# A change to a kernel

A Trainium2 kernel in raw Bass. Each change is traced through the code before it is run; then its result is given, and at the end why.

## The inputs

From the reference program:

~~~python
D_MODEL = 1024
BATCH = 1
SEQ = 256
DEPTH = 2
GRID_W = 64
CTX_LEN = 256
N_MIXERS = 2
N_HEADS = 16
N_KV_HEADS = 4
HEAD_DIM = 64
GROUP = N_HEADS // N_KV_HEADS
Q_WIDTH = N_HEADS * HEAD_DIM
KV_WIDTH = N_KV_HEADS * HEAD_DIM
WINDOW = 128
BLOCK = 128
SPAN = BLOCK + 2 * WINDOW
ROPE_BASE = 10000.0
AXIS_DIM = HEAD_DIM // 2
FOURIER_GROUPS = 4
FOURIER_GROUP_CH = D_MODEL // FOURIER_GROUPS
D_FF = 2816
N_MOD = 9
LN_EPS = 1e-5
ALPHA = (2.0 * DEPTH) ** 0.25
BETA = (8.0 * DEPTH) ** -0.25
NEG_INF = -1e30
N_ATTN_LAYERS = (DEPTH + N_MIXERS - 1) // N_MIXERS
N_FOURIER_LAYERS = (DEPTH + N_MIXERS - 2) // N_MIXERS
CHUNK = GRID_W
N_EVEN = (DEPTH + 1) // 2
N_ODD = DEPTH // 2
EPS = 1e-6
GDN_HEADS = 4
GDN_DK = 128
GDN_DV = 128
GDN_QK = GDN_HEADS * GDN_DK
GDN_V = GDN_HEADS * GDN_DV
SHORT_CONV = 3
GLA_HEADS = 4
GLA_DK = 64
GLA_DV = 128
GLA_QK = GLA_HEADS * GLA_DK
GLA_V = GLA_HEADS * GLA_DV
GLA_GATE_RANK = 16
GLA_GATE_TAU = 16.0
AB_WIDTH = sum(AB_SIZES)
HY_ORDER = 2
def setup_inputs(seed=0):
    out = dict(first_inputs(seed))
    for name, value in second_inputs(seed + 1).items():
        if name != "x":
            out[name + "_2"] = value
    return out
def setup_inputs(seed=0):
    import zlib
    import numpy as np
    out = dict(_drawn_inputs(seed))
    spreads = {}
    factors = {'mod_b': 3.771,
     'attn_bqkv': 8.0,
     'attn_sink': 8.0,
     'c_ctx_2': 3.108,
     'norm1_w_2': 7.355,
     'norm2_w_2': 7.185,
     'gdn_norm_w_2': 8.0,
     'gla_gate_b_2': 8.0,
     'gla_norm_w_2': 8.0,
     'hy_pos_b1_2': 8.0,
     'hy_pos_b2_2': 8.0,
     'hy_pos_b3_2': 7.248,
     'hy_freq_2': 8.0,
     'final_norm_w_2': 2.817}
    for name, (base, spread) in spreads.items():
        noise = np.random.default_rng([zlib.crc32(name.encode()), seed]).standard_normal(out[name].shape)
        drawn = base * np.exp(spread * noise) if base else spread * noise
        out[name] = jnp.asarray(drawn.astype(out[name].dtype))
    for name, factor in factors.items():
        out[name] = (out[name] * factor).astype(out[name].dtype)
    return out
~~~

## The kernel

This version passes the check below. Parts that the changes do not touch are left out, as marked.

~~~python
import math
import numpy as np
import concourse.bass as bass
from concourse import mybir
from contextlib import ExitStack, contextmanager
F32 = mybir.dt.float32
F32R = mybir.dt.float32r
U32 = mybir.dt.uint32
ALU = mybir.AluOpType
ACT = mybir.ActivationFunctionType
AX = mybir.AxisListType
P = 128
D = 1024
DT = D // P
T = 256
TT = T // P
# ... lines 17 to 19 left out
CH = 2048
NSLOT = 6
NH, NKV, HD = 16, 4, 64
# ... lines 23 to 25 left out
CK = 64
class Counter:
    def __init__(self, sem):
        self.sem, self.base, self.pending = sem, 0, 0
# ... lines 30 to 40 left out
class Core:
# ... lines 42 to 47 left out
        self.wbuf = self.sb("weight_ring", [P, NSLOT, CH])
        self.loaded = [self.counter(f"weights_loaded_{s}") for s in range(NSLOT)]
        self.used = self.counter("weights_used")
        self.banks = ctx.enter_context(nc.psum_tensor("banks", [P, 8, 512], F32))
        self.ps = [self.banks[:, b, :] for b in range(8)]
    def sb(self, name, shape, dt=F32):
        return self.ctx.enter_context(self.nc.sbuf_tensor(name, shape, dt))
# ... lines 55 to 64 left out
    def acc(self, j):
        return self.ps[j // 2][:, (j % 2) * T:(j % 2) * T + T]
    def take(self, name, n):
        return Mark(self.counter(name), n)
# ... lines 69 to 75 left out
    def weight(self, eng, g):
        eng.wait_ge(self.loaded[g % NSLOT].sem, 16 * (g // NSLOT + 1))
        return self.wbuf[:, g % NSLOT, :]
# ... lines 79 to 81 left out
        first = self.taken
# ... lines 83 to 92 left out
        self.sem, self.base, self.pending = counter.sem, counter.base, 0
# ... lines 94 to 96 left out
        self.m, self.after = m, after
# ... lines 98 to 106 left out
S = 3
class Tail:
    def __init__(self, core, kind, x, gate, gate_factor, s, modulation=None, affine=None, out=None, rows=None,
                 store=None, late=False, spread=None, signals=4, context=None):
        self.context = context
        if context is not None:
            context.stage()
        self.core, self.kind, self.x, self.s = core, kind, x, s
        self.gate, self.gate_factor, self.modulation, self.affine, self.out = gate, gate_factor, modulation, affine, out
        self.rows, self.store, self.late, self.spread_row = rows, store, late, spread
# ... lines 117 to 121 left out
        take = core.take
# ... lines 123 to 135 left out
            sp.dma_start(self.s["rows"][:, r, :], src).then_inc(self.rows_loaded.sem, 16)
# ... lines 137 to 143 left out
        core = self.core
# ... lines 145 to 174 left out
        core = self.core
# ... lines 176 to 202 left out
        core, nc, s = self.core, self.core.nc, self.s
# ... lines 204 to 228 left out
        core, nc, s = self.core, self.core.nc, self.s
# ... lines 230 to 236 left out
        core, nc, s = self.core, self.core.nc, self.s
# ... lines 238 to 246 left out
    def dve_reciprocal(self, dve, t, n, centre, step):
        nc, s = self.core.nc, self.s
        dve.wait_ge(self.root_ready.sem, self.root_ready.base + n)
        last = nc.vector.reciprocal(s["rstd"][:, t:t + 1], s["root"][:, t:t + 1])
        if centre:
            step(last)
            last = nc.vector.scalar_tensor_tensor(s["nmr"][:, t:t + 1], s["mv"][:, t, 0:1], -1.0, s["rstd"][:, t:t + 1],
                                                  ALU.mult, ALU.mult)
        last.then_inc(self.rstd_ready.sem, 1)
    def dve_variance(self, dve, t, centre, step):
        nc, s = self.core.nc, self.s
        last = nc.vector.bn_aggr(s["mv"][:, t, :], s["stats"][:, t, :, :])
# ... lines 259 to 263 left out
    def dve(self, dve, first_of=None):
        core, nc, s, x = self.core, self.core.nc, self.s, self.x
# ... lines 266 to 269 left out
        for n, (t, half) in enumerate(self.order):
# ... lines 271 to 273 left out
            signal, count = self.ready[n]
# ... lines 275 to 292 left out
                    step(nc.vector.tensor_tensor(x[:, u, :], x[:, u, :], s["rows"][:, 0, :], ALU.mult))
                    step(nc.vector.tensor_tensor(x[:, u, :], x[:, u, :], s["rows"][:, 1, :], ALU.add))
# ... lines 295 to 309 left out
                                                   s["rows"][:, 0, sl], ALU.mult, ALU.mult).then_inc(self.unit_dve.sem, 1)
# ... lines 311 to 322 left out
        self.core, self.x, self.rows = core, x, rows
        loaded = core.counter("tail_rows_loaded")
        self.loaded, self.count = loaded, loaded.base
        self.steps = core.take("x_refreshed", 2)
    def dve(self, dve, r):
        nc, row = self.core.nc, self.rows[:, r, :].unsqueeze(1).broadcast_to([P, TT, D])
        if r == 0:
            dve.wait_ge(self.loaded.sem, self.count)
        else:
            dve.wait_ge(self.steps.sem, self.steps.base + 1)
        nc.vector.tensor_tensor(self.x[:, :, :], self.x[:, :, :], row, ALU.mult if r == 0 else ALU.add)\
            .then_inc(self.steps.sem, 1)
    def done(self, eng):
        eng.wait_ge(self.steps.sem, self.steps.base + 2)
class FeedForward:
    def __init__(self, core, h, f, tail, sides=None, refresh=None, modulate=None, vector=None, before=None,
                 opening=None):
        self.opening = opening
        self.core, self.h, self.f, self.tail, self.sides, self.refresh = core, h, f, tail, sides, refresh
        self.modulate, self.vector, self.before = modulate, vector, before
        self.slots = Slots(sides["m"], sides["after"]) if sides else Slots(0, [])
        self.first = core.begin(self.slots.total())
        take = core.take
        self.split_hi, self.multiplied = take("ffn_weights_hi", 3 * PAIRS), take("ffn_multiplied", 3 * PAIRS - 1)
        self.h_hi, self.h_lo, self.first_lo = take("ffn_h_hi", DT), take("ffn_h_lo", DT), take("ffn_first_lo", 1)
# ... lines 348 to 353 left out
        core, at = self.core, self.slots.place
# ... lines 355 to 362 left out
    def pe(self, pe, nxt=None):
        core, nc, f, tail, at = self.core, self.core.nc, self.f, self.tail, self.slots.place
        wsplit, hs, hids = f["wsplit"], f["hs"], f["hids"]
        used, first = core.used, self.first
# ... lines 367 to 440 left out
    def act_first(self, act):
        core = self.core
# ... lines 443 to 446 left out
        raw = core.weight(act, self.first)
        core.nc.scalar.copy(self.f["wsplit"][:, 0, 0, :], raw).then_inc(self.split_hi.sem, 1)
# ... lines 449 to 451 left out
    def dve_first(self, dve):
        core, wsplit = self.core, self.f["wsplit"]
# ... lines 454 to 459 left out
    def act_h(self, act, k):
# ... lines 461 to 464 left out
        self.core.nc.scalar.copy(self.f["hs"][:, k, 0, :], self.h[:, k, :]).then_inc(self.h_hi.sem, 1)
    def dve_h(self, dve, k):
        hs = self.f["hs"]
        dve.wait_ge(self.h_hi.sem, self.h_hi.base + k + 1)
# ... lines 469 to 472 left out
        self.core.nc.vector.tensor_tensor(hs[:, k, 1, :], self.h[:, k, :], hs[:, k, 0, :].bitcast(F32), ALU.subtract)\
            .then_inc(self.h_lo.sem, 1)
    def act(self, act, nxt=None):
        core, nc, f, tail, at = self.core, self.core.nc, self.f, self.tail, self.slots.place
        wsplit, hids, sg, mul = f["wsplit"], f["hids"], f["silu"], f["product"]
        before, multiplied = self.before, self.multiplied
        def hidden_hi(q):
            act.wait_ge(self.gated.sem, self.gated.base + q + 1)
            nc.scalar.copy(hids[:, (q // 2) % 2, q % 2, 0, :], mul[:, q % 2, :]).then_inc(self.hid_hi.sem, 1)
# ... lines 482 to 498 left out
        for c in range(1, 3 * PAIRS):
# ... lines 500 to 504 left out
            raw = core.weight(act, self.first + at(c))
# ... lines 506 to 514 left out
            nc.scalar.copy(wsplit[:, c % S, 0, :], raw).then_inc(self.split_hi.sem, 1)
# ... lines 516 to 536 left out
    def dve(self, dve, nxt=None):
        core, nc, f, tail, at, used = self.core, self.core.nc, self.f, self.tail, self.slots.place, self.core.used
        wsplit, hids, sg, mul = f["wsplit"], f["hids"], f["silu"], f["product"]
        before, slots, sides = self.before, self.slots, self.sides
# ... lines 541 to 551 left out
        def modulation_rows(n):
            raw = core.weight(dve, self.first + slots.side(n))
# ... lines 554 to 566 left out
        def modulate(part):
            src, dst, scale, shift = self.modulate
            if part == 0:
                late = self.opening.late_loaded
                dve.wait_ge(late.sem, late.base + 16 * len(self.opening.later))
# ... lines 572 to 593 left out
        for c in range(1, 3 * PAIRS):
# ... lines 595 to 600 left out
            nc.vector.tensor_tensor(wsplit[:, c % S, 1, :], core.wbuf[:, (self.first + at(c)) % NSLOT, :],
                                    wsplit[:, c % S, 0, :].bitcast(F32), ALU.subtract).then_inc(used.sem, 2 if c == 1 else 1)
# ... lines 603 to 625 left out
class Linear:
    def __init__(self, core, h, f, tail):
        self.core, self.h, self.f, self.tail = core, h, f, tail
        self.first = core.begin(4)
        take, y = core.take, tail.y_ready
        tail.order = [(0, 0), (1, 0), (0, 1), (1, 1)]
        tail.ready = [(y, y.base + 1), (core.used, self.first + 2), (y, y.base + 2), (core.used, self.first + 4)]
        self.h_hi, self.h_lo = take("ffn_h_hi", DT), take("ffn_h_lo", DT)
        self.w_hi, self.w_lo = take("ffn_weights_hi", 3), take("linear_weights_lo", 3)
# ... lines 635 to 637 left out
    def pe(self, pe, nxt=None):
        core, nc, h, tail, wsplit, hs = self.core, self.core.nc, self.h, self.tail, self.f["wsplit"], self.f["hs"]
# ... lines 640 to 645 left out
        def split(tt, c):
            pe.wait_ge(self.w_lo.sem, self.w_lo.base + c)
            w = wsplit[:, c - 1, :, :]
            for i in range(4):
                k = 4 * (c % 2) + i
                pe.wait_ge(self.h_lo.sem, self.h_lo.base + (k + 4) % DT + 1)
# ... lines 652 to 667 left out
    def act(self, act, nxt=None):
        core, nc, wsplit, hs = self.core, self.core.nc, self.f["wsplit"], self.f["hs"]
        def h_hi(k):
            nc.scalar.copy(hs[:, k, 0, :], self.h[:, k, :]).then_inc(self.h_hi.sem, 1)
        def w_hi(c):
            raw = core.weight(act, self.first + c)
            nc.scalar.copy(wsplit[:, c - 1, 0, :], raw).then_inc(self.w_hi.sem, 1)
# ... lines 675 to 687 left out
    def dve(self, dve, nxt=None):
        core, nc, wsplit, hs = self.core, self.core.nc, self.f["wsplit"], self.f["hs"]
        def h_lo(k):
            dve.wait_ge(self.h_hi.sem, self.h_hi.base + (k + 4) % DT + 1)
            nc.vector.tensor_tensor(hs[:, k, 1, :], self.h[:, k, :], hs[:, k, 0, :].bitcast(F32), ALU.subtract)\
                .then_inc(self.h_lo.sem, 1)
        def w_lo(c):
            dve.wait_ge(self.w_hi.sem, self.w_hi.base + c)
            nc.vector.tensor_tensor(wsplit[:, c - 1, 1, :], core.wbuf[:, (self.first + c) % NSLOT, :],
                                    wsplit[:, c - 1, 0, :].bitcast(F32), ALU.subtract).then_inc(self.w_lo.sem, 1)
        self.tail.dve_column(dve)
        for k in range(4, DT):
            h_lo(k)
        w_lo(1)
        for k in range(4):
            h_lo(k)
        w_lo(2), w_lo(3)
        self.tail.dve_coefficients(dve)
        if nxt is not None:
            nxt.tail.dve_column(dve)
        self.tail.dve(dve, nxt)
        if nxt is None:
            self.tail.dve_out(dve, 5), self.tail.dve_out(dve, 7)
def run(core, a, b=None, c=None):
# ... lines 712 to 740 left out
def linear_tiles(core, pe, w, h, outs):
    for j, out in enumerate(outs):
        for k in range(DT):
            last = core.nc.tensor.matmul(out, w[:, k * 2 * P + j * P:k * 2 * P + j * P + P], h[:, k, :],
                                         start=(k == 0), stop=(k == DT - 1))
    return last
class Opening:
    def __init__(self, core, cpad, c_cols, bias, mod, partial, h, scale_1, vectors, now, soon, later):
        self.core, self.cpad, self.c_cols, self.bias, self.mod, self.partial = core, cpad, c_cols, bias, mod, partial
        self.h, self.scale_1, self.vectors, self.now, self.soon, self.later = h, scale_1, vectors, now, soon, later
        self.n = core.plan[0]
        self.first = core.begin(self.n)
        take = core.take
# ... lines 754 to 760 left out
        core = self.core
# ... lines 762 to 772 left out
        core, nc, n = self.core, self.core.nc, self.n
# ... lines 774 to 794 left out
    def act(self, act, nxt=None):
        core, nc = self.core, self.core.nc
# ... lines 797 to 800 left out
        for c in range(self.n):
# ... lines 802 to 804 left out
            nc.scalar.copy(self.partial[:, c % 2, :], core.ps[4 + c % 2][:, 0:2 * P]).then_inc(self.copied.sem, 1)
# ... lines 806 to 811 left out
    def dve(self, dve, nxt=None):
        core, nc, n = self.core, self.core.nc, self.n
        nc.vector.memset(self.cpad, 0.0).then_inc(self.cleared.sem, 1)
        dve.wait_ge(self.inputs.sem, self.inputs.base + 16 * len(self.now))
        dve.wait_ge(self.turned.sem, self.turned.base + n)
        nc.vector.tensor_tensor(self.mod[:, 0:2 * n, :], core.ps[7][:, 0:4 * n].rearrange("p (m i) -> p m i", i=2),
                                self.bias[:, 0:2 * n].unsqueeze(2).broadcast_to([P, 2 * n, 2]), ALU.add)\
            .then_inc(self.steps.sem, 1)
        dve.wait_ge(self.steps.sem, self.steps.base + 1)
        nc.vector.tensor_scalar(self.scale_1, self.mod[:, DT:2 * DT, 1], 1.0, None, ALU.add).then_inc(self.steps.sem, 1)
        dve.wait_ge(self.steps.sem, self.steps.base + 2)
        dve.wait_ge(self.h_loaded.sem, self.h_loaded.base + 16)
        for k in range(0, DT, 2):
            nc.vector.tensor_scalar(self.h[:, k, :], self.h[:, k, :], self.scale_1[:, k:k + 1], self.mod[:, k:k + 1, 1],
                                    ALU.mult, ALU.add).then_inc(self.h_dve.sem, 1)
        nxt.dve_first(dve)
# ... lines 828 to 830 left out
class ContextNorm:
    def __init__(self, core, rows, out, scale, shift, factor, s):
        self.core, self.rows, self.out, self.scale, self.shift, self.factor, self.s = core, rows, out, scale, shift, factor, s
# ... lines 834 to 851 left out
        last.then_inc(self.var_ready.sem, 1)
# ... lines 853 to 864 stand in the diff
                .then_inc(self.unit_done.sem, 1)
# ... lines 866 to 869 left out
        core = self.core
# ... lines 871 to 878 left out
        core = self.core
# ... lines 880 to 885 left out
def attention(core, h, hc, out, a, refresh):
    nc, used = core.nc, core.used
    q, kk, v, sm, pt, st = a["q"], a["k"], a["v"], a["sm"], a["pt"], a["stat"]
    first = core.taken
    take = core.take
    pairs = [(t, b) for t in range(DT) for b in range(TT)]
    N = len(pairs)
    ctx_done, biased, turned, roped = take("attn_ctx_projected", 2), take("attn_biased", 7), take("attn_rotated", 5), take("attn_roped", 15)
    scores_ready, max_ready, exp_done = take("scores_ready", N), take("attn_max", N), take("attn_exp", N)
# ... lines 895 to 900 stand in the diff
    ropes = [(kk[:, 0, :, :], 4)] + [(q[:, 2 * c:2 * c + 2, :], c) for c in range(4)]
    with core.block() as block:
        @block.sync
        def _(sp):
# ... lines 905 to 910 stand in the diff
                nc.tensor.matmul(core.ps[bank][:, :], a["swap"][:, :], flat(x), start=True, stop=True).then_inc(turned.sem, 1)
# ... lines 912 to 946 left out
                last.then_inc(pv_done.sem, 1)
# ... lines 948 to 959 stand in the diff
# ... lines 960 to 971 left out
        def _(dve):
# ... lines 973 to 982 left out
            def queries(c):
                dve.wait_ge(used.sem, used.base + Q + c + 1)
                for t in (2 * c, 2 * c + 1):
                    last = nc.vector.tensor_scalar(q[:, t, :], core.acc(t), bq[:, t:t + 1], HD ** -0.5, ALU.add, ALU.mult)
                last.then_inc(biased.sem, 1)
            def top(p):
# ... lines 989 to 994 left out
                step(nc.vector.scalar_tensor_tensor(s[:, 1, :], s[:, 0, :], -1.0, a["less_sink"][:, head:head + 5:4],
                                                    ALU.mult, ALU.min))
                nc.vector.tensor_tensor(s[:, 2, :], s[:, 1, :], a["less_sink"][:, head:head + 5:4], ALU.subtract)\
                    .then_inc(max_ready.sem, 1)
            def normalize(p):
# ... lines 1000 to 1003 left out
# ... lines 1004 to 1010 stand in the diff
                for t in range(2):
# ... lines 1012 to 1025 stand in the diff
            rope(3)
# ... lines 1027 to 1034 left out
        def _(act):
            def copy_out(t):
                act.wait_ge(pv_done.sem, pv_done.base + 2 * t + 2)
                nc.scalar.copy(out[:, t, :], core.ps[4 + t % 2][:, 0:T]).then_inc(o_copied.sem, 1)
            def turn_back(p):
                act.wait_ge(p_turned.sem, p_turned.base + p + 1)
# ... lines 1041 to 1046 stand in the diff
                if p >= 4:
# ... lines 1048 to 1055 left out
                        copy_out((p - 3) // 2)
# ... lines 1057 to 1062 stand in the diff
    f_ready, f_copied = core.counter("fourier_out_ready"), core.counter("fourier_out_copied")
    G = D // 256
    with core.block() as block:
        @block.tensor
        def _(pe):
            def features(g):
                for t in range(TT):
                    if g >= 2:
                        pe.wait_ge(uv_copied.sem, uv_copied.base + 2 * (g - 2) + t + 1)
                    for k in range(2):
                        last = nc.tensor.matmul(core.ps[2 * (g % 2) + t][:, :], h[:, 2 * g + k, t * P:t * P + P],
                                                cs[:, k, 0:2, :].rearrange("p a n -> p (a n)"),
                                                start=(k == 0), stop=(k == 1))
                    last.then_inc(uv_ready.sem, 1)
# ... lines 1077 to 1089 left out
            features(0)
            for g in range(G):
# ... lines 1092 to 1101 stand in the diff
                nc.scalar.copy(uv[:, g % 2, t, :, :].rearrange("p a n -> p (a n)"), core.ps[2 * (g % 2) + t][:, :])\
                    .then_inc(uv_copied.sem, 1)
            context.act_unit(act)
        @block.vector
# ... lines 1106 to 1117 stand in the diff
HALVES = (0, CK)
RECURRENT = 29568
# ... lines 1120 to 1125 left out
def conv_tiles(core, dve, b, step, convd, slot, tiles):
    nc, w, raw = core.nc, core.col("ab_conv"), b["raw"]
# ... lines 1128 to 1140 left out
def project_tokens(core, pe, bank, w, src):
    for t in range(TT):
        for k in range(DT):
            last = core.nc.tensor.matmul(core.ps[bank][:, t * T:t * T + T], src[:, k, t * P:t * P + P],
                                         w[:, k * T:k * T + T], start=(k == 0), stop=(k == DT - 1))
    return last
def ab_gla(core, h, hc, b, loads, gate_loads):
    nc, used = core.nc, core.used
    first = core.taken
    take = core.take
# ... lines 1151 to 1163 left out
    with core.block() as block:
# ... lines 1165 to 1173 left out
        def _(pe):
# ... lines 1175 to 1180 left out
            def both(c, project):
                w = core.weight(pe, first + c)
                project(core, pe, ring(), w, hc).then_inc(ctx_ready.sem, 1)
                project(core, pe, ring(), w, h).then_inc(used.sem, 1)
            def rows(n):
                if n >= 2:
                    pe.wait_ge(ex_s.sem, ex_s.base + JOB_AT[n - 1])
                    pe.wait_ge(gl_s.sem, gl_s.base + 2 * n - 2)
                for d in range(2):
                    for hd in range(NG):
                        last = nc.tensor.matmul(row_bank(n, d)[:, hd * P:hd * P + P],
                                                g[:, n, 4 * d + hd:4 * d + hd + 1].broadcast_to([P, P]), b["tri"][:, d, :],
                                                start=True, stop=True)
                    last.then_inc(row_s.sem, 1)
            w = core.weight(pe, first + LK)
            project_features(core, pe, ring(), w, hc).then_inc(ctx_ready.sem, 1)
# ... lines 1197 to 1230 left out
            project_tokens(core, pe, ring(), w, hc).then_inc(ctx_ready.sem, 1)
            rows(2)
            project_tokens(core, pe, ring(), w, h).then_inc(used.sem, 1)
            rows(3)
        @block.scalar
        def _(act):
# ... lines 1237 to 1239 left out
            def out(dst, src, signal, count):
                act.wait_ge(signal.sem, signal.base + count)
                bank = RING[n[0] % 4]
                nc.scalar.copy(dst, src(bank)).then_inc(evac.sem, 1)
# ... lines 1244 to 1267 left out
            raw = lambda slot: b["raw"][:, 2 * slot:2 * slot + 2, 1:T + 1]
            out(b["lk"][:, :, 0:T], two, ctx_ready, 1)
            act.wait_ge(small.sem, small.base + 1)
            nc.scalar.copy(b["sm"][0:64, :], core.ps[0][0:64, :]).then_inc(small_copied.sem, 1)
# ... lines 1272 to 1303 left out
        def _(dve):
# ... lines 1305 to 1307 left out
            nc.vector.memset(b["raw"][:, :, T + 1:T + 2], 0.0).then_inc(padded.sem, 1)
# ... lines 1309 to 1375 left out
def ab_gdn(core, h, hc, b):
    nc, used = core.nc, core.used
    first = core.taken
    take = core.take
# ... lines 1380 to 1398 left out
    with core.block() as block:
# ... lines 1400 to 1403 left out
        def _(pe):
# ... lines 1405 to 1454 left out
            project_features(core, pe, ring(), w, hc).then_inc(ctx_ready.sem, 1)
# ... lines 1456 to 1469 left out
            project_features(core, pe, ring(), w, hc).then_inc(ctx_ready.sem, 1)
# ... lines 1471 to 1473 left out
            project_features(core, pe, ring(), core.weight(pe, first + GQ[0]), h).then_inc(used.sem, 1)
            step(3)
            keys(0), keys(1)
            project_features(core, pe, ring(), core.weight(pe, first + GQ[1]), h).then_inc(used.sem, 1)
            step(4)
            keys(2), keys(3)
            project_features(core, pe, ring(), core.weight(pe, first + LG[0]), h).then_inc(used.sem, 1)
            step(5)
            project_features(core, pe, ring(), core.weight(pe, first + LG[1]), h).then_inc(used.sem, 1)
# ... lines 1483 to 1487 left out
            project_features(core, pe, ring(), core.weight(pe, first + GZ[0]), h).then_inc(used.sem, 1)
            step(7)
            project_features(core, pe, ring(), core.weight(pe, first + GZ[1]), h).then_inc(used.sem, 1)
# ... lines 1491 to 1506 left out
        def _(act):
# ... lines 1508 to 1528 left out
            def raw(job):
# ... lines 1530 to 1575 left out
        def _(dve):
# ... lines 1577 to 1595 left out
            def update(i):
                for d in range(2):
                    c = SCAN_ORDER[d][i]
                    dve.wait_ge(kv.sem, kv.base + 2 * i + d + 1)
                    for t in range(2):
                        last = nc.vector.scalar_tensor_tensor(s[:, 2 * d + t, :], s[:, 2 * d + t, :],
                                                              b["lgl"][:, 2 * d + t, c:c + 1],
                                                              core.ps[d][:, t * P:t * P + P], ALU.mult, ALU.add)
                    last.then_inc(state.sem, 1)
# ... lines 1605 to 1638 left out
def gdn_solve(core, b):
# ... lines 1640 to 1642 left out
    take = core.take
# ... lines 1644 to 1667 left out
    with core.block() as block:
# ... lines 1669 to 1804 left out
        def _(dve):
# ... lines 1806 to 1810 left out
            def update(s):
                u, lv = s % UNITS, s // UNITS + 1
                dve.wait_ge(wp_ready.sem, wp_ready.base + s + 1)
                size = 2 * W if lv < LEVELS - 1 else W
                nc.vector.tensor_tensor(xw[:, u, 0:size], xw[:, u, 0:size], core.ps[u][:, 0:size], ALU.subtract)\
                    .then_inc(updated.sem, 1)
# ... lines 1817 to 1892 left out
def gdn_scan(core, b):
    nc = core.nc
    s, u, o, gz = b["s"], b["u"], b["o_rows"], b["gz"]
    take = core.take
# ... lines 1897 to 1916 left out
    with core.block() as block:
# ... lines 1918 to 1965 left out
        def _(act):
# ... lines 1967 to 1972 left out
            for i in range(LATENT, LATENT + 2):
                for d in range(2):
# ... lines 1975 to 1977 left out
                    nc.scalar.copy(o[r, n - TT, :], bank_of(d, i)[r, :]).then_inc(out_s[d].sem, 1)
# ... lines 1979 to 1995 left out
        def _(dve):
            for i in range(1, STEPS):
                for d in range(2):
# ... lines 1999 to 2001 left out
                    nc.vector.tensor_tensor(u[r, d, :], b["u0"][r, n, 4 * d:4 * d + 4, :].rearrange("p h t -> p (h t)"),
                                            bank_of(d, i)[r, :], ALU.subtract).then_inc(u_s[d].sem, 1)
# ... lines 2004 to 2045 left out
def hyena(core, h, b, z, loads):
    nc, used, first, take = core.nc, core.used, core.taken, core.take
    raw, u, kp, km, ks, prod, zt, bw = (b[n] for n in ("raw", "u", "kp", "km", "kspec", "prod", "zt", "bw"))
# ... lines 2049 to 2067 left out
        bank = y_bank(n, j // 4) + j % 4 // 2
        return core.ps[bank][:, (j % 2) * T:(j % 2) * T + T]
    with core.block() as block:
# ... lines 2071 to 2076 left out
        def _(pe):
            def project(c):
# ... lines 2079 to 2081 left out
                linear_tiles(core, pe, w, h, [core.ps[c % 2][:, 0:T], core.ps[c % 2][:, T:2 * T]]).then_inc(used.sem, 1)
# ... lines 2083 to 2180 left out
        def _(act):
# ... lines 2182 to 2193 left out
            def ring_out(r, dst):
                act.wait_ge(r_ready.sem, r_ready.base + r + 1)
                nc.scalar.copy(dst, core.ps[6 + r % 2][:, :]).then_inc(r_copied.sem, 1)
# ... lines 2197 to 2218 left out
        def _(dve):
# ... lines 2220 to 2223 left out
            nc.vector.memset(raw[:, :, T + 1:T + 2], 0.0).then_inc(padded.sem, 1)
# ... lines 2225 to 2233 left out
            def phase(i):
                dve.wait_ge(mlp_ready.sem, mlp_ready.base + i + 1)
                mlp_step(nc.vector.tensor_scalar(t1[:, :], core.ps[2][0:64, 0:T], par[0:64, i:i + 1], par[0:64, 3:4],
                                                 ALU.add, ALU.mult))
                mlp_step(nc.vector.tensor_scalar(t2[:, :], t1[:, :], 1 / (2 * math.pi), MAGIC, ALU.mult, ALU.add))
                mlp_step(nc.vector.tensor_scalar(t2[:, :], t2[:, :], -MAGIC, None, ALU.add))
                mlp_step(nc.vector.scalar_tensor_tensor(t1[:, :], t2[:, :], -C1, t1[:, :], ALU.mult, ALU.add))
                mlp_step(nc.vector.scalar_tensor_tensor(t1[:, :], t2[:, :], -C2, t1[:, :], ALU.mult, ALU.add))
                mlp_step(nc.vector.tensor_scalar(t1[:, :], t1[:, :], PISAFE, -PISAFE, ALU.min, ALU.max))
# ... lines 2243 to 2257 left out
            def product(n, m):
# ... lines 2259 to 2270 left out
                nc.vector.tensor_tensor(pi, pi, bw[:, :], ALU.subtract).then_inc(p_done.sem, 1)
# ... lines 2272 to 2308 left out
def load(core, pairs, later=()):
# ... lines 2310 to 2341 left out
def program(nc, a, out):
    with ExitStack() as ctx:
        core = Core(nc, ctx, a["weights"], PLAN)
# ... lines 2345 to 2349 left out
        core.col = lambda name: cols[:, COL_AT[name][0]:COL_AT[name][0] + COL_AT[name][1]]
# ... lines 2351 to 2353 left out
        core.ident, core.ones_mean, core.ones = (consts[:, i, :] for i in range(3))
        selector = core.sb("selector", [P, 5])
        core.selector = selector[:, 0:2]
        core.ln_eps, core.rms_eps, core.q_eps = (selector[:, i:i + 1] for i in (2, 3, 4))
        core.one = consts[:, 2, 0:1]
        space, top = {}, [0]
        tail_small = dict(column=(small[:, 0:8], small[:, 80:88]), scale=small[:, 8:16], shift=small[:, 16:24],
# ... lines 2361 to 2365 left out
        def phase(name, size, splits):
            with ExitStack() as scope:
                get = lambda n, shape, dt: scope.enter_context(nc.sbuf_tensor(f"{name}_{n}", shape, dt))
# ... lines 2369 to 2377 stand in the diff
        def carve(*shape, parts=P):
            n = int(np.prod(shape))
            v = space["arena"][0:parts, top[0]:top[0] + n]
            top[0] += n
            assert top[0] <= space["size"], top[0]
            if len(shape) == 2:
                v = v.rearrange("p (a b) -> p a b", a=shape[0])
            elif len(shape) == 3:
                v = v.rearrange("p (a b c) -> p a b c", a=shape[0], b=shape[1])
            elif len(shape) == 4:
                v = v.rearrange("p (a b c d) -> p a b c d", a=shape[0], b=shape[1], c=shape[2])
            return v
# ... lines 2390 to 2409 left out
        def tail_space(spread, mix, rows=None, xn=None):
# ... lines 2411 to 2416 left out
        def sides_of(stage, crow):
# ... lines 2418 to 2422 left out
            return dict(m=s["m"], after=s["after"], jobs=jobs)
        def first_block():
            hc = carve(DT, T)
            crow = {(0, 0): carve(D), (0, 1): carve(D)}
            crow[(1, 0)], crow[(1, 1)] = crow[(0, 1)], crow[(0, 0)]
            rows = carve(2, D)
            o = side
            table = top[0]
            at = dict(mask=carve(TT, P), cos=carve(T), sin=carve(T), swap=carve(P), bv=carve(T), sink=carve(NH))
# ... lines 2432 to 2438 stand in the diff
                tables = [(at["mask"], a["mask"]), (at["cos"], a["rope"][:, 0, :]), (at["sin"], a["rope"][:, 1, :]),
# ... lines 2440 to 2444 left out
                tail = Tail(core, "ln", cx, vec(0, 2, 1), 0.5 / ALPHA, tail_space(spread, mix),
                            modulation=(vec(0, 4, 1), vec(0, 3, 1)), affine=ln(0, 0), out=hc, late=True, spread=0)
                ctx_ffn = FeedForward(core, hf, f, tail, sides_of(0, crow), modulate=(xm, hf, vec(0, 1), vec(0, 0)),
                                      opening=opening)
# ... lines 2449 to 2459 stand in the diff
                            modulation=(vec(0, 7), vec(0, 6)), affine=ln(0, 1), out=hf, rows=ln_rows(0, 1), spread=0, signals=2)
                project = Linear(core, o, f, tail)
                refresh = Refresh(core, x, rows)
                tail = Tail(core, "ln", x, vec(0, 8), 0.5 / ALPHA, tail_space(spread, mix, rows),
                            modulation=(vec(1, 1), vec(1, 0)), affine=ln(0, 2), out=hf, rows=ln_rows(0, 2), spread=1)
                ffn_a = FeedForward(core, hf, f, tail, sides_of(2, crow), refresh, before=project)
                refresh = Refresh(core, x, rows)
                tail = Tail(core, "ln", x, vec(1, 2), 0.5 / ALPHA, tail_space(spread, mix, rows),
                            modulation=(vec(1, 4), vec(1, 3)), affine=ln(1, 0), out=hf, rows=ln_rows(1, 0), spread=0)
# ... lines 2469 to 2480 stand in the diff
                project = Linear(core, o, f, tail)
                refresh = Refresh(core, x, rows)
                tail = Tail(core, "ln_rms", x, vec(1, 8), 0.5 / ALPHA, tail_space(spread, mix, rows, xn),
                            modulation=(vec(2, 1), vec(2, 0)), affine=norm("norm1", 2), out=hf, rows=ln_rows(1, 2), spread=1,
                            context=context)
# ... lines 2486 to 2492 stand in the diff
            hc = side
            b = dict(qkv=carve(20, T), gz=y[:, 0:NG, :], lg=y[:, NG:2 * NG, :], g=carve(TK, 8), beta=carve(TK, 8),
                     gc=carve(2, TK, 8), tri=carve(3, P), levels=carve(2, 7, CK), masks=carve(2, 2, CK),
                     gla_mask=carve(2, P))
            mid = top[0]
            b |= dict(la=carve(4, 2 * T), lt=carve(4, 2 * T), dd_k=carve(6, NG, CK))
            top[0] -= 6 * NG * CK
            b |= dict(lq=carve(2, T), lk=carve(2, 2 * T), lv=carve(TK, 512), carry=carve(2 * T), qr=carve(4, T), kr=carve(4, T), qe=carve(4, T), latt=carve(4, 4, P),
                      lkd=carve(4, TK, P), lgl=carve(4, 8), ls=carve(4, P), raw=carve(8, T + 2), sm=carve(2 * T),
# ... lines 2502 to 2536 left out
        def hyena_mixer(z):
            tables = ("hy_z", "hy_w1", "hy_w2", "hy_w3", "hy_filt", "hy_win", "hy_fwd", "hy_inv")
            b = dict(u=carve(16, T), kspec=carve(2, 2, D), prod=carve(2, 2, D), raw=carve(8, T + 2), zt=carve(TT, D),
                     hy_filt=carve(2 * 2 * D, parts=64), hidden=carve(T, parts=64), t1=carve(T, parts=64), t2=carve(T, parts=64),
                     hy_z=carve(T, parts=33), hy_w1=carve(64, parts=33), hy_w2=carve(64, parts=64), hy_w3=carve(64, parts=64),
# ... lines 2542 to 2552 stand in the diff
# ... lines 2553 to 2555 left out
                            modulation=(vec(3, 1), vec(3, 0)), affine=norm("norm1", 3), out=hf, spread=1)
# ... lines 2557 to 2565 stand in the diff
                            modulation=(vec(3, 4), vec(3, 3)), affine=norm("norm2", 3), out=hf, spread=0, signals=2)
# ... lines 2567 to 2714 left out
~~~

## The check

Each version is built for the chip and then run in the instruction-level simulator with its race detector on. The run must end, and the outputs must be finite and agree with the reference within bounds. A version can fail by a data race, a semaphore race, a deadlock, NaN or inf, wrong values, a read of memory that it has not written, or a refusal by the build. The simulator fills memory that was never written with NaN and refuses most reads of bytes that still belong to an earlier tile.

## Change 1, to the kernel above

~~~diff
--- before.py
+++ after.py
@@ -853,12 +853,14 @@
     def dve_reciprocal(self, dve):
         dve.wait_ge(self.root_ready.sem, self.root_ready.base + 1)
         self.core.nc.vector.reciprocal(self.s["rstd"], self.s["root"]).then_inc(self.steps.sem, 1)
-    def act_unit(self, act):
+    def act_root(self, act):
         core, nc, s = self.core, self.core.nc, self.s
         act.wait_ge(self.var_ready.sem, self.var_ready.base + 1)
         for t in range(TT):
             last = nc.scalar.activation(s["root"][:, t:t + 1], s["mv"][:, t, 1:2], ACT.Sqrt, bias=core.rms_eps)
         last.then_inc(self.root_ready.sem, 1)
+    def act_unit(self, act):
+        nc, s = self.core.nc, self.s
         act.wait_ge(self.steps.sem, self.steps.base + 2)
         for t in range(TT):
             nc.scalar.activation(self.rows[:, t, :], self.rows[:, t, :], ACT.Identity, scale=s["rstd"][:, t:t + 1])\
@@ -895,6 +897,9 @@
     p_ready, p_turned, pt_ready = take("attn_p_ready", N), take("attn_p_turned", N), take("attn_pt_ready", N)
     pv_done, o_copied = take("attn_pv_done", N), take("attn_o_copied", DT)
     dsteps = take("dve_steps", 4 * N)
+    h_hi, h_lo, w_hi, w_lo = (take(n, k) for n, k in (("ffn_h_hi", 2), ("ffn_h_lo", 2), ("ffn_weights_hi", 5), ("linear_weights_lo", 5)))
+    hs, wsplit = a["hs"], a["wsplit"]
+    PASSES = ((0, 0), (0, 1), (1, 0))
     SCORES = ((0, 1), (6, 7))
     K, V, Q = 0, 1, 2
     flat = lambda x: x.rearrange("p a t -> p (a t)")
@@ -905,6 +910,25 @@
             core.load_ahead(sp)
         @block.tensor
         def _(pe):
+            def parts(n):
+                pe.wait_ge(w_lo.sem, w_lo.base + n)
+                return wsplit[:, n % 2, 0, :], wsplit[:, n % 2, 1, :]
+            def features(w, outs):
+                for j, out_j in enumerate(outs):
+                    for k in range(DT):
+                        for m, y in PASSES:
+                            last = nc.tensor.matmul(out_j, w[m][:, k * 2 * P + j * P:k * 2 * P + j * P + P], hs[:, k, y, :],
+                                                    start=(k == 0 and m + y == 0), stop=(k == DT - 1 and m == 1))
+                return last
+            def rows(w, bank):
+                pe.wait_ge(h_lo.sem, h_lo.base + 2)
+                for t in range(TT):
+                    for k in range(DT):
+                        for m, y in PASSES:
+                            last = nc.tensor.matmul(core.ps[bank][:, t * T:t * T + T], hs[:, k, y, t * P:t * P + P],
+                                                    w[m][:, k * T:k * T + T], start=(k == 0 and m + y == 0),
+                                                    stop=(k == DT - 1 and m == 1))
+                return last
             def rotate(n):
                 x, bank = ropes[n]
                 pe.wait_ge(biased.sem, biased.base + (1 if n == 0 else n + 3))
@@ -948,12 +972,10 @@
             w = core.weight(pe, first + K)
             linear_tiles(core, pe, w, h, [core.ps[4][:, 0:T], core.ps[4][:, T:2 * T]]).then_inc(ctx_done.sem, 1)
             linear_tiles(core, pe, w, hc, [core.ps[5][:, 0:T], core.ps[5][:, T:2 * T]]).then_inc(used.sem, 1)
-            w = core.weight(pe, first + V)
-            project_tokens(core, pe, 6, w, h).then_inc(ctx_done.sem, 1)
-            project_tokens(core, pe, 7, w, hc).then_inc(used.sem, 1)
+            project_tokens(core, pe, 7, core.weight(pe, first + V), hc).then_inc(ctx_done.sem, 1)
+            rows(parts(V), 6).then_inc(used.sem, 1)
             for c in range(4):
-                w = core.weight(pe, first + Q + c)
-                linear_tiles(core, pe, w, h, [core.acc(2 * c), core.acc(2 * c + 1)]).then_inc(used.sem, 1)
+                features(parts(Q + c), [core.acc(2 * c), core.acc(2 * c + 1)]).then_inc(used.sem, 1)
                 rotate(c)
             pe.wait_ge(roped.sem, roped.base + 9)
             scores(0)
@@ -1004,7 +1026,16 @@
                 for e in range(2):
                     last = nc.vector.tensor_scalar(sm[:, p % 4, e, :], sm[:, p % 4, e, :], s[:, 5, e:e + 1], None, ALU.mult)
                 last.then_inc(p_ready.sem, 1)
-            refresh.dve(dve, 0)
+            def weight_lo(n):
+                dve.wait_ge(w_hi.sem, w_hi.base + n)
+                nc.vector.tensor_tensor(wsplit[:, n % 2, 1, :], core.wbuf[:, (first + n) % NSLOT, :],
+                                        wsplit[:, n % 2, 0, :].bitcast(F32), ALU.subtract)\
+                    .then_inc(w_lo.sem, 1)
+            for n in range(2):
+                k = slice(4 * n, 4 * n + 4)
+                dve.wait_ge(h_hi.sem, h_hi.base + n + 1)
+                nc.vector.tensor_tensor(hs[:, k, 1, :], h[:, k, :], hs[:, k, 0, :].bitcast(F32), ALU.subtract)\
+                    .then_inc(h_lo.sem, 1)
             nc.vector.tensor_scalar(a["less_sink"][:, :], a["sink"][:, :], -1.0, None, ALU.mult)
             for s, signal in ((0, ctx_done), (1, used)):
                 dve.wait_ge(signal.sem, signal.base + 1)
@@ -1012,14 +1043,20 @@
                     last = nc.vector.tensor_scalar(kk[:, s, t, :], core.ps[4 + s][:, t * T:t * T + T], bk[:, t:t + 1],
                                                    None, ALU.add)
                 last.then_inc(biased.sem, 1)
-            refresh.dve(dve, 1)
-            for s, (signal, count) in enumerate(((ctx_done, 2), (used, 2))):
+                if s == 0:
+                    weight_lo(V)
+            weight_lo(Q)
+            refresh.dve(dve, 0)
+            for s, signal, count in ((1, ctx_done, 2), (0, used, 2)):
                 dve.wait_ge(signal.sem, signal.base + count)
                 for t in range(TT):
                     last = nc.vector.tensor_tensor(v[:, s, t, :], core.ps[6 + s][:, t * T:t * T + T], a["bv"][:, :], ALU.add)
                 if s:
-                    last.then_inc(biased.sem, 1)
+                    refresh.dve(dve, 1)
+            last.then_inc(biased.sem, 1)
             for c in range(4):
+                if c < 3:
+                    weight_lo(Q + c + 1)
                 queries(c)
                 if c < 3:
                     rope(c)
@@ -1041,6 +1078,14 @@
                 if p >= 2:
                     act.wait_ge(pv_done.sem, pv_done.base + p - 1)
                 nc.scalar.copy(pt[:, p % 2, :, :], core.banks[:, 2:4, :]).then_inc(pt_ready.sem, 1)
+            for n in range(2):
+                k = slice(4 * n, 4 * n + 4)
+                nc.scalar.copy(hs[:, k, 0, :], h[:, k, :]).then_inc(h_hi.sem, 1)
+            for n in range(V, Q + 4):
+                raw = core.weight(act, first + n)
+                if n >= 3:
+                    act.wait_ge(used.sem, used.base + n - 1)
+                nc.scalar.copy(wsplit[:, n % 2, 0, :], raw).then_inc(w_hi.sem, 1)
             for p in range(N):
                 s = st[:, p % 4, :, :]
                 act.wait_ge(max_ready.sem, max_ready.base + p + 1)
@@ -1057,6 +1102,7 @@
             turn_back(N - 1)
             copy_out(DT - 1)
     core.stage_done()
+WARM_END = 4
 def fourier(core, h, out, cs, uv, refresh, context):
     nc = core.nc
     uv_ready, uv_copied = core.counter("fourier_uv_ready"), core.counter("fourier_uv_copied")
@@ -1092,10 +1138,14 @@
                 if g + 1 < G:
                     features(g + 1)
                 tokens(g)
+            for n in range(WARM_END):
+                nc.tensor.matmul(core.ps[6][:, 0:T], core.ident[:, :], h[:, 0, :], start=True, stop=True)
         @block.scalar
         def _(act):
             for n in range(2 * G):
                 g, t = n // 2, n % 2
+                if n == 6:
+                    context.act_root(act)
                 act.wait_ge(uv_ready.sem, uv_ready.base + n + 1)
                 if g >= 2:
                     act.wait_ge(f_ready.sem, f_ready.base + g - 1)
@@ -1106,12 +1156,13 @@
         def _(dve):
             refresh.dve(dve, 0), refresh.dve(dve, 1)
             for g in range(G):
-                if g == 2:
+                if g == 1:
                     context.dve_variance(dve)
+                if g == 3:
+                    context.dve_reciprocal(dve)
                 dve.wait_ge(f_ready.sem, f_ready.base + g + 1)
                 nc.vector.tensor_copy(out[:, 2 * g:2 * g + 2, :].rearrange("p m t -> p (m t)"),
                                       core.ps[4 + g % 2][:, :]).then_inc(f_copied.sem, 1)
-            context.dve_reciprocal(dve)
     uv_ready.advance(2 * G), uv_copied.advance(2 * G), f_ready.advance(G), f_copied.advance(G)
 NG = 4
 TK = 2 * TT
@@ -2369,9 +2420,10 @@
                 outer = dict(space)
                 space["arena"], space["size"] = get("arena", [P, size], F32), size
                 if splits:
-                    space["splits"] = dict(wsplit=get("weights_split", [P, 3, 2, CH], F32R),
-                                           hs=get("h_split", [P, DT, 2, T], F32R),
-                                           hids=get("hidden_split", [P, 2, 2, 2, T], F32R))
+                    space["splits"] = dict(wsplit=get("weights_split", [P, splits, 2, CH], F32R),
+                                           hs=get("h_split", [P, DT, 2, T], F32R))
+                if splits == 3:
+                    space["splits"].update(hids=get("hidden_split", [P, 2, 2, 2, T], F32R))
                 top[0] = 0
                 yield
                 space.update(outer)
@@ -2432,7 +2484,7 @@
             top[0] = table
             cs = carve(2, 3, T)
             cx, xm, xn = rows, o, hc.rearrange("p j t -> p (j t)").rearrange("p (t n) -> p t n", t=TT)
-            with phase("ffn_0", 5120, True):
+            with phase("ffn_0", 5120, 3):
                 f, spread, mix = ffn_space()
                 partial = spread[0][:, 0:4 * P].rearrange("p (a n) -> p a n", a=2)
                 cpad = spread[0][:, 4 * P:4 * P + 32 * DT].rearrange("p (j n) -> p j n", j=DT)
@@ -2449,11 +2501,11 @@
                 tail = Tail(core, "ln", x, vec(0, 2), 0.5 / ALPHA, tail_space(spread, mix, rows),
                             modulation=(vec(0, 4), vec(0, 3)), affine=ln(0, 0), out=hf, rows=ln_rows(0, 0), spread=1)
                 run(core, opening, ctx_ffn, FeedForward(core, hf, f, tail, sides_of(1, crow), before=ctx_ffn))
-            with phase("attention", 10320, False):
+            with phase("attention", 10320, 2):
                 at |= dict(q=carve(DT, T), k=carve(2, 2, T), v=carve(2, TT, T), sm=carve(4, 2, 2 * T), pt=carve(2, 2, 2 * T),
-                           stat=carve(4, 6, 2), less_sink=carve(NH))
+                           stat=carve(4, 6, 2), less_sink=carve(NH), **space["splits"])
                 attention(core, hf, hc, o, at, Refresh(core, x, rows))
-            with phase("ffn_1", 5120, True):
+            with phase("ffn_1", 5120, 3):
                 f, spread, mix = ffn_space()
                 load(core, [], [(cs, a["dft"]), (xn, a["ctx_2_rows"])])
                 tail = Tail(core, "ln", x, vec(0, 5), 1.0 / ALPHA, tail_space(spread, mix, rows),
@@ -2469,12 +2521,12 @@
                 ffn_b = FeedForward(core, hf, f, tail, sides_of(3, crow), refresh, before=ffn_a,
                                     vector=(crow[(1, 0)], broadcast(2, "c_rows")))
                 run(core, project, ffn_a, ffn_b)
-            with phase("fourier", 2048, False):
+            with phase("fourier", 2048, 0):
                 uv = carve(2, TT, 2, T)
                 arrive(core)
                 context = ContextNorm(core, xn, o, vec(2, 1, 1), vec(2, 0, 1), (scale_1, norm("norm1", 2)[0]), tail_small)
                 fourier(core, hf, o, cs, uv, Refresh(core, x, rows), context)
-            with phase("ffn_2", 5120, True):
+            with phase("ffn_2", 5120, 3):
                 f, spread, mix = ffn_space()
                 tail = Tail(core, "ln", x, vec(1, 5), 1.0 / ALPHA, tail_space(spread, mix, rows),
                             modulation=(vec(1, 7), vec(1, 6)), affine=ln(1, 1), out=hf, rows=ln_rows(1, 1), spread=0, signals=2)
@@ -2486,7 +2538,7 @@
                 ffn_a = FeedForward(core, hf, f, tail, sides_of(4, crow), refresh, before=project,
                                     vector=(crow[(1, 1)], broadcast(3, "c_rows")))
                 run(core, project, ffn_a)
-        with phase("first", 7680, False):
+        with phase("first", 7680, 0):
             first_block()
         flat = hf[:, :, :].rearrange("p j t -> p (j t)")
         def recurrent_mixer(y):
@@ -2542,11 +2594,11 @@
                      hy_fwd=carve(TT, 2, T), hy_inv=carve(2, 2, T), hy_win=carve(TT, D), kp=flat_side.rearrange("p (t n) -> p t n", t=TT), km=carve(TT, D),
                      bw=carve(512))
             hyena(core, hf, b, z, [(b[n], a[n]) for n in tables])
-        with phase("late", 2048, False):
+        with phase("late", 2048, 0):
             y = carve(DT, T)
-            with phase("recurrent", RECURRENT + 2 * NG * CK + 96, False):
+            with phase("recurrent", RECURRENT + 2 * NG * CK + 96, 0):
                 recurrent_mixer(y)
-            with phase("ffn_3", 8192, True):
+            with phase("ffn_3", 8192, 3):
                 f, spread, mix = ffn_space()
                 crow, xn = {(1, 0): carve(D)}, carve(TT, D)
                 tail = Tail(core, "rms", x, vec(2, 2), 1.0, tail_space(spread, mix, None, xn),
@@ -2557,9 +2609,9 @@
                 ffn_a = FeedForward(core, hf, f, tail, sides_of(5, crow), before=project,
                                     vector=(crow[(1, 0)], broadcast(2, "c_rows")))
                 run(core, project, ffn_a)
-            with phase("hyena", 29504, False):
+            with phase("hyena", 29504, 0):
                 hyena_mixer(y)
-            with phase("ffn_4", 8192, True):
+            with phase("ffn_4", 8192, 3):
                 f, spread, mix = ffn_space()
                 row, xn = carve(1, D), carve(TT, D)
                 tail = Tail(core, "rms", x, vec(3, 2), 1.0, tail_space(spread, mix, None, xn),
~~~

### Trace

1. Hunks in order.
 - ContextNorm: `act_unit` is split into `act_root` (Sqrt, `root_ready`) and `act_unit`.
 - attention setup: marks `ffn_h_hi` 2, `ffn_h_lo` 2, `ffn_weights_hi` 5, `linear_weights_lo` 5; buffers `hs`, `wsplit`.
 - PE: `parts`, `features`, `rows`; the V and Q projections become three passes over split operands, banks 6, 7 and 0 to 3.
 - DVE: low-part subtractions, refresh moved later, v evacuated in the order s=1, s=0.
 - ACT: the high-part copies.
 - fourier: four extra matmuls into bank 6; `act_root` at n == 6; variance at g == 1; reciprocal at g == 3.
 - `phase`: `splits` becomes a count; attention receives 2; the other calls pass 3 or 0.

2. ContextNorm order. Could ACT or DVE stall? DVE at g=1 runs `dve_variance`, ending in `last.then_inc(self.var_ready.sem, 1)`. ACT reaches n=6 after copies 0 to 5; copies 4 and 5 need `f_ready` 1, and n=6 itself later needs `f_ready` 2. `act_root` waits `var_ready` 1, which DVE raises after copying only g=0, then raises `root_ready`. DVE at g=3 has passed `f_ready` 3, which needs no uv copy after copy 5, so `dve_reciprocal` meets a `root_ready` that ACT posts before copy 6. PE's tokens(3) needs copies 6 and 7, which follow `act_root`. No cycle appears. `act_unit` still waits `steps.base + 2`, and variance still precedes reciprocal on DVE. `act_unit` drops `core`; its printed body uses only `nc`, `s` and `self`.

3. Warm matmuls. `core.ps[6][:, 0:T]` is 256 fp32 columns, half a bank. fourier's features write banks 0 to 3 and its output is read from `core.ps[4 + g % 2]`, so bank 6 has no printed reader there. `core.ident` is 128 by 128 and `h[:, 0, :]` is 128 by 256, both F32, legal for TensorE. These matmuls raise no semaphore: could a later write to `h` overtake their reads? In ffn_2 `hf` is an output of the Tail that follows Linear's matmuls, and the Trainium skill's TensorE page states that matmuls start and complete in program order. A Tail waiting on later PE results therefore waits past them.

4. Space and keys. Attention bytes per partition: arena 10320*4 = 41280, `wsplit` 2*2*2048*4 = 32768, `hs` 8*2*256*4 = 16384, total 90432. ffn_0 in the same scope takes 20480 + 49152 + 16384 + 8192 = 94208, so attention is smaller than a phase that already fits. `hids` exists only with 3, and attention asks only for `hs` and `wsplit`, merged through `**space["splits"]`.

5. h split. ACT n=0 copies `h[:, 0:4, :]` to `hs[:, 0:4, 0, :]`, n=1 copies 4:8; `h_hi` goes 1, 2. DVE waits `h_hi.base + n + 1`, subtracts, and raises `h_lo` to 2. PE's `rows` waits `h_lo.base + 2` before any read of `hs`; `features` comes after it on the same queue. All eight k and both halves are written. `h` comes from an earlier stage; in the old code PE's first `linear_tiles` on `h` also had only the weight wait, so the ordering rests on the boundary between blocks, which now serves ACT and DVE alike. The boundary's own lines are not printed.

6. Weight split. The order n = 1..5 uses slots `n % 2` = 1, 0, 1, 0, 1.
 - n=1: ACT waits loaded, copies to slot 1, `w_hi` 1. DVE `weight_lo(V)` waits `w_hi` 1, raises `w_lo` 1. PE `parts(V)` waits `w_lo` 1.
 - n=3: slot 1 again; ACT waits `used.base + 2`, raised by V's `rows`, the last reader of slot 1.
 - n=5: ACT waits `used.base + 4`, raised by features of Q1, which is n=3. n=4 waits 3, raised by Q0.
 DVE writes the low half of a slot only after `w_hi` n, so it inherits ACT's release wait. DVE reads `core.wbuf` without its own loaded wait; ACT's wait before `w_hi` n covers it.
 Could the ring slot be refilled early? `used` for each chunk is raised by a matmul behind `w_lo` n, after both ACT and DVE have read the raw weight. PE's raw V read, the hc projection, precedes that matmul in PE order. Closed.

7. Deadlock walk. PE: K on h gives `ctx_done` 1; K on hc gives `used` 1; V on hc gives `ctx_done` 2; V on h needs `w_lo` 1. DVE: kk s=0 after `ctx_done` 1, `weight_lo(V)`, kk s=1 after `used` 1, `weight_lo(Q)` after `w_hi` 2, where ACT n=2 has no used wait. Then v s=1 at `ctx_done` 2, v s=0 at `used` 2. c=0: `weight_lo(3)` needs `used` 2 through ACT, already true; `queries(0)` waits `used` 3, PE's Q0, which needs `w_lo` 2. c=1: `weight_lo(4)` needs `used` 3; `queries(1)` waits `used` 4, needing `w_lo` 3. c=2: `weight_lo(5)` needs `used` 4. c=3: `used` 6. PE's `rotate(1)` waits biased 4, from `queries(0)`; that query needs only Q0. The chain runs through.

8. Counts and banks. biased: kk 1 and 2, one for v, four queries: 7, matching `take("attn_biased", 7)`. The v increment now sits after the loop on s=0, t=1; v s=1 precedes it in DVE's FIFO. V on h goes to bank 6 and on hc to bank 7, and DVE reads `core.ps[6 + s]` with s=1 gated by `ctx_done` 2 and s=0 by `used` 2: operands and signals match the swap. DVE may read bank 7 while PE writes bank 6; the Trainium skill's PSUM page makes the collision one of bank and quadrant, so distinct banks are safe. scores on banks 6 and 7 come after PE has passed biased waits above 3.

9. Accumulation. For each output, start is true only at k=0, pass (0,0); stop at k=7, pass (1,0), the last. 24 matmuls per group. Halves of a bank run in sequence, so the second group's cleared bits do not harm finished data, as the PSUM page says bits, not data, are cleared. The three passes give hi*hi + hi*lo + lo*hi. In `rows` lhsT is 128 tokens and rhs 256 columns; in `features` the reverse roles. Index `k * 2 * P + j * P` reaches 2047 at the end.

10. Moved refresh. Did its wait on `tail_rows_loaded` protect something else, such as `a["sink"]`? That counter belongs to the Refresh rows; the loads of the tables and DVE lines 973 to 982 are left out. `modulate` in ffn_0 waits on `late_loaded` for all of `opening.later`, a separate signal. Nothing printed makes `sink` depend on the moved wait. Step 1 of refresh still waits `steps.base + 1`, and the printed attention lines read neither `x` nor `rows` otherwise. The new loops bind `n` and `k` inside the engine functions; whether a hidden helper closes over such a name is not printed.

11. Weighing. No printed line leaves an access open or a wait unmet. The riskiest new access is the overwrite of `wsplit` slot 1 at n=3, closed by `act.wait_ge(used.sem, used.base + n - 1)`. The remaining risk lies in hidden lines, the sink load and the block boundary. The forecast is a pass.

Verdict before the run: it passes the check (chance of passing: 83 in 100).

### Result

The version passed the check. It also gave the right result on a Trainium2 chip.

## Why change 1 passed

A near version failed with a data race:

~~~text
PsumBankConflict: PSUM bank conflict (core 0): DVE READ(banks) and the earlier PE WRITE(banks) both use PSUM bank 6, partitions 0-31, and nothing orders them: the earlier instruction is PE instruction #2848 and engine DVE is only synchronized with PE instructions through #2844.
Prior Instruction I-3082 :  PE Matmult out=[dt.float32@banks_set+3072:[[4096, 128], [1, 256]]] in=[dt.float32r@attention_weights_split_set+4352:[[8192, 128], [1, 256]], dt.float32r@attention_h_split_set+512:[[4096, 128], [1, 128]]] start_tensor_calc=False stop_tensor_calc=False tile_size=(128, 128) tile_position=(0, 0) 
[cut]
~~~

From that version to this one:

~~~diff
--- before.py
+++ after.py
@@ -1048,12 +1048,11 @@
             weight_lo(Q)
             refresh.dve(dve, 0)
-            for s, (signal, count) in enumerate(((ctx_done, 2), (used, 2))):
+            for s, signal, count in ((1, ctx_done, 2), (0, used, 2)):
                 dve.wait_ge(signal.sem, signal.base + count)
                 for t in range(TT):
                     last = nc.vector.tensor_tensor(v[:, s, t, :], core.ps[6 + s][:, t * T:t * T + T], a["bv"][:, :], ALU.add)
                 if s:
-                    last.then_inc(biased.sem, 1)
-                else:
                     refresh.dve(dve, 1)
+            last.then_inc(biased.sem, 1)
             for c in range(4):
                 if c < 3:
~~~

The place most easily broken is V's evacuation. The old code raised `ctx_done` 2 after the `h` projection into bank 6 and `used` 2 after the `hc` projection into bank 7. Change 1 swaps this: `project_tokens(core, pe, 7, ..., hc)` raises `ctx_done` and `rows(parts(V), 6)` raises `used`. DVE must swap too, and `for s, signal, count in ((1, ctx_done, 2), (0, used, 2)):` does, so `core.ps[6 + s]` reads bank 7 after `ctx_done` 2 and bank 6 after `used` 2.

The near version kept `((ctx_done, 2), (used, 2))`, so s=0 read bank 6 after only the bank 7 projection. The message fits: `banks_set+3072` is 6*512, bank 6. The weight offset 4352 is slot 1 (4096) plus 256 and the h offset 512 is k=1, so the PE write is the fourth matmul of `rows`. DVE was synchronized only through #2844, likely the last `hc` matmul, four before #2848.

The deciding rule is in the message: a read and a write of one PSUM bank and quadrant by two different engines must be ordered. The Trainium skill's PSUM page agrees, and calls it a hardware error on the chip. The near version on a chip: not run. Moving `last.then_inc(biased.sem, 1)` after the loop keeps one v increment, so 2+1+4=7 holds.

The trace in hindsight. Step 8 decided it: "operands and signals match the swap" pairs each bank with the signal of its own projection, the point at which the near version failed. One statement is false: step 1 says that the V and Q projections become three passes over split operands in banks 6, 7 and 0 to 3, but V on `hc` into bank 7 stays a plain `project_tokens` on the raw weight, as steps 6 and 7 have it. The slip does not touch the verdict. The final ranking named the `wsplit` overwrite as riskiest; it is closed as step 6 shows, but the near version's fault was the bank pairing that step 8 closed. Step 2 rested on left-out lines for what `tokens` waits on, step 5 on the unprinted boundary between blocks, step 8 on the `scores` body, and step 10 on the sink load and hidden helpers. The passing run settles those doubts for the simulator, and the chip gave the right result.

To carry over. When a change swaps which projection fills which PSUM bank and which semaphore each raises, pair every evacuating read's bank with the signal of the matmuls that write that bank, not with the old order of signals.
